# A change to a kernel

A Trainium2 kernel in raw Bass. Each change is traced through the code before it is run; then its result is given, and at the end why.

## The inputs

From the reference program:

~~~python
D_MODEL = 1024
BATCH = 1
SEQ = 256
DEPTH = 2
MEM_LEN = 256
DA_HEADS = 8
DA_HEAD_DIM = 64
DA_V_DIM = 2 * DA_HEAD_DIM
DA_WIDTH = DA_HEADS * DA_V_DIM
QK_WIDTH = DA_HEADS * 2 * DA_HEAD_DIM
LAMBDA_INIT_SCALE = 0.1
CONV_WIDTH = 512
CONV_K = 3
MEM_HEADS = 4
MEM_HEAD_DIM = 128
MEM_WIDTH = MEM_HEADS * MEM_HEAD_DIM
N_BRANCH = 3
ROPE_THETA = 10000.0
Q_BLOCK = 128
N_EXPERTS = 16
N_GROUPS = 4
EXPERTS_PER_GROUP = N_EXPERTS // N_GROUPS
TOP_K = 2
D_FF_EXPERT = 512
EXPERT_BLOCK = 128
LN_EPS = 1e-5
RMS_EPS = 1e-5
DEEPNORM_ALPHA = (2 * DEPTH) ** 0.25
DEEPNORM_BETA = (8 * DEPTH) ** -0.25
IN_SIZES = (QK_WIDTH, QK_WIDTH, DA_WIDTH, CONV_WIDTH, CONV_WIDTH, CONV_WIDTH, MEM_WIDTH, N_BRANCH * D_MODEL)
IN_COLS = sum(IN_SIZES)
IN_SPLITS = tuple(sum(IN_SIZES[:i + 1]) for i in range(len(IN_SIZES) - 1))
CTX_LEN = 256
GRID_W = 64
HEAD_DIM = 64
A_Q_HEADS = 6
A_KV_HEADS = 2
F_GROUPS = 4
F_GROUP_CH = 64
C_Q_HEADS = 6
C_KV_HEADS = 2
WINDOW = 128
NORM_EPS = 1e-6
def setup_inputs(seed=0):
    out = dict(first_inputs(seed))
    for name, value in second_inputs(seed + 1).items():
        if name != "x":
            out[name + "_2"] = value
    return out
def setup_inputs(seed=0):
    import zlib
    import numpy as np
    out = dict(_drawn_inputs(seed))
    spreads = {}
    factors = {'mem': 3.428,
     'lambda_q1': 8.0,
     'lambda_k1': 2.909,
     'lambda_q2': 6.58,
     'lambda_k2': 6.841,
     'diff_subln_g': 8.0,
     'w_mem_kv': 3.347,
     'w_br_mem': 3.481,
     'router_bias': 8.0,
     'b_ada_2': 3.621,
     'g_mix_2': 4.895,
     'q_norm_2': 8.0,
     'k_norm_2': 8.0,
     'sink_2': 8.0}
    for name, (base, spread) in spreads.items():
        noise = np.random.default_rng([zlib.crc32(name.encode()), seed]).standard_normal(out[name].shape)
        drawn = base * np.exp(spread * noise) if base else spread * noise
        out[name] = __import__('jax').numpy.asarray(drawn.astype(out[name].dtype))
    for name, factor in factors.items():
        out[name] = (out[name] * factor).astype(out[name].dtype)
    return out
~~~

## The kernel

This version passes the check below. Parts that the changes do not touch are left out, as marked.

~~~python
from contextlib import ExitStack, contextmanager
import math
import concourse.bass as bass
from concourse import mybir
ALU = mybir.AluOpType
ACT = mybir.ActivationFunctionType
F32 = mybir.dt.float32
I32 = mybir.dt.int32
AX_X = mybir.AxisListType.X
P = 128
D = 1024
DC = D // P
# ... lines 13 to 18 left out
CC = CONV // P
# ... lines 20 to 30 left out
KH = DC // 2
DOWN_PLACES = ((2, 0, 1, 5), (2, 1, 5, 0))
X_BANKS, CTX_TURN_BANKS = ((7, 0), (3, 2)), ((7, 6), (3, 2))
# ... lines 34 to 37 left out
LATE_SLOTS = [(2, 0, 1, 3, 4, 5)[i % 6] for i in range(3 + 2 + FU2 + 6)]
# ... lines 39 to 69 left out
class Counts:
    def __init__(self, engine):
        self.engine, self.k, self.loops = engine, {}, []
# ... lines 73 to 78 left out
    def next(self, name, n=1):
        self.k[name] = self.k.get(name, 0) + n
        return self.value(name)
    @contextmanager
    def loop(self, eng, n, name):
        key = f"{self.engine} {name}"
        steps = LOOP_STEPS.get(key, {})
        before = dict(self.k)
        with eng.Fori(0, n) as i:
            self.loops.append((i, steps))
            yield i
            self.loops.pop()
# ... lines 91 to 96 left out
def build(nc, a, out):
    ctx = ExitStack()
    with ctx:
# ... lines 100 to 111 left out
        s_loaded = [sem(f"slot{i}_loaded") for i in range(RING)]
        s_free = sem("slots_free")
        s_full = {"act": sem("psum_full_for_act"), "dve": sem("psum_full_for_dve")}
# ... lines 115 to 156 left out
        s_first = sem("first_product_copied")
# ... lines 158 to 182 left out
        ring = sb("ring", [P, RING, TILE])
# ... lines 184 to 189 left out
        before = sb("before", [P, P])
# ... lines 191 to 221 left out
        def view(start, *shape):
# ... lines 223 to 228 left out
            elif len(shape) == 3:
# ... lines 230 to 285 left out
        late_rows = view(6144, TC, D)
# ... lines 287 to 308 left out
        down_rows = [ff[:, 4 * i:4 * i + 4, 0:T] for i in range(2 * TC)]
# ... lines 310 to 322 left out
        bank = [banks[:, i, :] for i in range(8)]
# ... lines 324 to 326 left out
        def row_parts(ap):
            return ap.rearrange("p (q t) -> p q t", t=T)
# ... lines 329 to 331 left out
        def _(sp):
# ... lines 333 to 340 left out
            def tile(src, slot=None, start=0):
                s = at[0] % RING if slot is None else slot
# ... lines 343 to 346 left out
            for l in range(DEPTH):
# ... lines 348 to 381 left out
                if l == DEPTH - 1:
                    sp.wait_ge(s_ctx, 1)
                    for tc in range(TC):
                        sp.dma_start(XR[:, tc, :, T:2 * T], row_parts(a["ctx_2"][tc * P:tc * P + P, :])) \
# ... lines 386 to 422 left out
            late = list(LATE_SLOTS)
            for c in range(3):
                tile(a["w_in_2"][3 + c], late.pop(0))
            for c in range(2):
                tile(a["w_out_2"][2 + c], late.pop(0))
            for u in range(FU2):
                tile(a["w_ffn_2"][FU2 + u], late.pop(0))
            for b, (c0, kh) in enumerate(DOWN_BLOCKS):
                for half in range(2):
                    tile(a["w_down_late"][2 * b + half][:, 0:2 * kh * 512], late.pop(0))
# ... lines 433 to 473 left out
        def pairs2(l):
            us = []
            for kind in (0, 1):
                for hp in range(3):
                    for qb in range(TC):
                        us.append((kind, hp, qb, 0, 4))
                    if tokens2(l) > T:
                        for qb in range(TC, 2 * TC):
                            us.append((kind, hp, qb, TC, 2))
# ... lines 483 to 492 left out
        def _(pe):
# ... lines 494 to 498 left out
            def mm(out, weights, moving, start, stop, more=False):
                ins = nc.tensor.matmul(out, weights, moving, start=start, stop=stop)
                if unsent[0] and (more or not stop):
                    ins.then_inc(s_free, unsent[0])
                    unsent[0] = 0
                return ins
# ... lines 505 to 508 left out
            def free(b):
                if b in last:
                    pe.wait_ge(*last.pop(b))
# ... lines 512 to 527 left out
            def next_tile(slot=None):
                s = at[0] % RING if slot is None else slot
                at[0] += 1
                pe.wait_ge(s_loaded[s], C.next(f"loaded{s}", 16))
                return s
            def used(n=1):
                unsent[0] += n
            def slot(s, k, n):
                return ring[:, s, 0:k * n].rearrange("p (k n) -> p k n", k=k)
            def feature_product(w, chunk, src, nt, who, kc=DC, normed=False, turned=False):
                b = ring_bank(who)
                for k in range(kc):
                    if normed:
                        pe.wait_ge(s_norm, C.next("norm"))
                    if turned:
                        row_chunk(k)
# ... lines 544 to 554 left out
            def tile_features(src, nt, who, kc=DC, width=512, fresh=False):
                s = next_tile()
                for c in range(width // P):
                    if fresh and c == 0:
                        fresh_product(slot(s, kc, width))
                    else:
                        feature_product(slot(s, kc, width), c, src, nt, who, kc)
                used()
            def unit(src, sums, summed=0, between=None, last_but_one=None, kh=KH, width=512):
                if kh == KH:
                    wa, wb = (slot(next_tile(), DC, 512) for half in range(2))
                else:
                    w_ = slot(next_tile(), CC, D)
                    wa, wb = w_[:, :, 0:512], w_[:, :, 512:D]
                lo, hi, first, second = slice(0, kh), slice(kh, 2 * kh), slice(0, P), slice(P, T)
                n = C.next("unit_read", 6) - 6
                def product(b, rows, w):
                    free(b)
                    for c in range(0, 512, width):
                        for k in range(kh):
                            ins = mm(bank[b][:, c:c + width], rows[:, k, :], w[:, k, c:c + width],
                                     start=(k == 0), stop=(k == kh - 1), more=(c + width < 512))
                    return ins
# ... lines 578 to 582 left out
                product(0, src[:, lo, first], wa[:, lo, :]).then_inc(s_full["act"], 1)
                last[0] = (s_first, C.next("first"))
                handed(product(1, src[:, hi, first], wa[:, hi, :]), 1, 1)
# ... lines 586 to 589 left out
                handed(product(3, sums[:, 3 * kh:4 * kh, :], wb[:, hi, :]), 3, 4)
                tile_sum_ready()
                handed(product(5, sums[:, 0:kh, :], wa[:, lo, :]), 5, 5)
                tile_sum_ready()
                handed(product(2, sums[:, 2 * kh:3 * kh, :], wb[:, lo, :]), 2, 3)
                tile_sum_ready()
                handed(product(6, sums[:, 1 * kh:2 * kh, :], wb[:, hi, :]), 6, 2)
# ... lines 597 to 599 left out
                handed(product(4, src[:, hi, second], wa[:, hi, :]), 4, 6)
                used(2 if kh == KH else 1)
            def token_blocks(src):
                w = slot(next_tile(), CC, D)
# ... lines 604 to 677 left out
            def row_chunk(k):
# ... lines 679 to 682 left out
            def rows_turned(row, banks_):
                by_vector, by_act = banks_
                pe.wait_ge(s_late_rows_v, C.next("late_rows_v"))
                free(by_vector)
                for j in range(4):
                    ins = nc.tensor.transpose(bank[by_vector][:, j * P:j * P + P],
                                              row[:, 2 + j // 2, (j % 2) * P:(j % 2) * P + P], ident[:])
                ins.then_inc(s_full["dve"], 1)
                last[by_vector] = (s_late_norm_v, C.next("late_norm_v", KH))
                pe.wait_ge(s_late_rows_a, C.next("late_rows_a"))
                free(by_act)
                for j in range(4):
                    ins = nc.tensor.transpose(bank[by_act][:, j * P:j * P + P],
                                              row[:, j // 2, (j % 2) * P:(j % 2) * P + P], ident[:])
                ins.then_inc(s_full["act"], 1)
                last[by_act] = (s_late_norm_a, C.next("late_norm_a", KH))
            def expert_pair(pr, take, done):
# ... lines 700 to 709 left out
                for b, i in ((0, 0), (1, 2)):
                    free(b)
                    w = [slot(take(i + e), DC, FF1) for e in range(2)]
# ... lines 713 to 725 left out
                w = [slot(take(4 + e), FF1 // P, D) for e in range(2)]
# ... lines 727 to 742 left out
                pe.wait_ge(*last.pop(0))
                all_read()
            def expert_pairs():
                xg_copied, yex_copied = [], []
                def gather(pr):
# ... lines 748 to 755 left out
                    xg_copied.append((last[3], last[2]))
# ... lines 757 to 779 left out
                for pr in range(PAIRS):
# ... lines 781 to 784 left out
                    for b in (0, 1):
                        free(b)
                        w = [slot(next_tile(), DC, FF1) for e in range(2)]
# ... lines 788 to 811 left out
                    w = [slot(next_tile(), FF1 // P, D) for e in range(2)]
# ... lines 813 to 821 left out
                    yex_copied.append(last[6])
                def last_scatter():
                    scatter(PAIRS - 1)
                    pe.wait_ge(*last.pop(0))
                return more, last_scatter
            in2 = []
            def context_chunk(n):
                if n % 4 == 0:
                    in2.append(slot(next_tile(), DC, 512))
# ... lines 831 to 856 left out
            for half in range(2):
                pe.wait_ge(*x_copied[half])
                if half:
                    next_tile()
                for c, b in enumerate(FIRST_BANKS):
                    for k in range(4 * half, 4 * half + 4):
                        ins = mm(bank[b][:, 0:T], slot(0, DC, 512)[:, k, c * P:c * P + P], X[:, k, 0:T],
# ... lines 864 to 881 left out
            for l in range(DEPTH):
# ... lines 883 to 910 left out
                def partial_sums(t):
                    w = slot(next_tile(), DC, 512)
# ... lines 913 to 930 left out
                for s in range(len(UNITS1) + 3):
# ... lines 932 to 963 left out
                    if 0 <= s - 3 < len(UNITS1):
                        what, h, n = UNITS1[s - 3]
                        pe.wait_ge(*copied.pop(s - 3))
# ... lines 967 to 986 left out
                unit(oT, o_sums, summed=ROWS_SUMMED * l + 5, last_but_one=lambda: turned.append(turned_merged(0, 0)))
                w = []
                for tc in range(TC):
                    for t in range(2):
                        if tc == 0:
                            w.append(slot(next_tile(), DC, 512))
                        if tc == 0 and t == 1:
                            turned.append(turned_merged(1, 1))
                            turned.append(turned_merged(1, 0))
                        b = ring_bank("dve")
                        for k in range(DC):
                            if tc + t == 0 and k == 0:
                                pe.wait_ge(*turned[0])
                            if tc + t == 0 and k == 2:
                                turned.append(turned_merged(0, 1))
# ... lines 1002 to 1042 left out
                begun = (dict(C.k), dict(last), unsent[0])
# ... lines 1044 to 1047 left out
                with pe.Else():
                    C.k, unsent[0] = dict(begun[0]), begun[2]
                    last.clear()
                    last.update(begun[1])
# ... lines 1052 to 1080 left out
            def row_unit(weights, tokens, sums, kh, lo_ready=None, hi_ready=None, sums_ready=None, each_used=None,
                         after_second=None, after_fourth=None, after_fifth=None):
# ... lines 1083 to 1085 left out
                lo, hi = slice(0, kh), slice(kh, 2 * kh)
                n = C.next("unit_read", 6) - 6
                def product(b, rows, w, ready=None):
                    free(b)
                    for tc in range(TC):
                        for k in range(kh):
                            if ready and tc == 0:
                                ready(k)
                            ins = mm(bank[b][:, tc * T:tc * T + T], rows[:, k, tc * P:tc * P + P], w[:, k, :],
                                     start=(k == 0), stop=(k == kh - 1))
                    return ins
# ... lines 1097 to 1101 left out
                product(0, x_[:, lo, :], ll, lo_ready).then_inc(s_full["act"], 1)
                last[0] = (s_first, C.next("first"))
                handed(product(1, x_[:, hi, :], hl, hi_ready), 1, 1)
                if after_second:
                    after_second()
                if sums_ready:
                    sums_ready()
                handed(product(2, t4, hh), 2, 4)
# ... lines 1110 to 1112 left out
                handed(product(3, c_[:, lo, :], ll), 3, 3)
# ... lines 1114 to 1116 left out
                handed(product(4, t2, hh), 4, 2)
# ... lines 1118 to 1120 left out
                handed(product(5, t1, lh), 5, 5)
# ... lines 1122 to 1125 left out
                handed(product(6, c_[:, hi, :], hl), 6, 6)
                used()
            def mix_units(out_of, fourier_out):
# ... lines 1129 to 1134 left out
                    if k == 1:
                        pe.wait_ge(*out_of[1])
                for u in range(2):
                    w = slot(next_tile(3 + u), DC, 512)
                    quarters = (w[:, 0:KH, 0:T], w[:, KH:DC, 0:T], w[:, KH:DC, T:2 * T], w[:, 0:KH, T:2 * T])
                    row_unit(quarters, h2, (o_t1, o_t2, o_t4), KH, lo_ready=heads if u == 0 else None,
                             hi_ready=other_heads if u == 0 else None,
                             sums_ready=(lambda: pe.wait_ge(s_tsum, C.next("tsum"))) if u == 0 else None)
                for tc in range(TC):
                    rows_turned(mix_rows[tc], X_BANKS[tc])
            def down_units():
                for u, places in enumerate(DOWN_PLACES):
                    def quarter(s_):
                        start = down_late if s_ == 5 else 0
                        return ring[:, s_, start:start + FK2 * T].rearrange("p (k n) -> p k n", k=FK2)
                    def sums_ready():
                        next_tile(places[2])
                        next_tile(places[3])
                        if u == 0:
                            pe.wait_ge(s_tsum, C.next("tsum", FU2 - FU2 // 2))
                    def turned():
                        for tc in range(TC):
                            rows_turned(down_rows[tc], X_BANKS[tc])
                    if u == 0:
                        pe.wait_ge(s_ff_half, 2 * FU2 - 1)
                    next_tile(places[0])
                    row_unit([quarter(s_) for s_ in places], ff, (ff_t1, ff_t2, ff_t4), FK2,
                             hi_ready=lambda k: k == 0 and next_tile(places[1]), sums_ready=sums_ready, each_used=used,
                             after_second=(lambda: gain_row(down_diag[:, 0:8, :], (6, 7))) if u == 0 else None,
                             after_fourth=(lambda: gain_row(down_diag[:, 8:16, :], (6, 7))) if u == 0 else None,
                             after_fifth=turned if u else None)
# ... lines 1166 to 1172 stand in the diff
                            for k in range(KH):
                                if each and c == 0:
                                    each(k)
                                ins = mm(bank[b][:, c * T:c * T + T], weights[:, k, c * P:c * P + P], tokens[:, k, :],
                                         start=(k == 0), stop=(k == KH - 1))
# ... lines 1178 to 1190 stand in the diff
                        pe.wait_ge(s_tsum, C.next("tsum"))
                    full(gate_up(6, sum3, hc[:, 0:KH, :]), 6, "dve")
                    full(gate_up(4, w[:, 0:KH, 2 * P:4 * P], h_t1), 4, "dve")
                    if u:
                        full(gate_up(1, w[:, KH:DC, 0:2 * P], hx[:, KH:DC, :]), 1, "dve")
                    if u == 0:
                        pe.wait_ge(s_tsum, C.next("tsum"))
                    full(gate_up(3, w[:, KH:DC, 2 * P:4 * P], h_t4), 3, "dve")
                    pe.wait_ge(s_wsum, C.next("wsum"))
                    full(gate_up(2, sum4, hc[:, KH:DC, :]), 2, "dve")
                    used()
            def hidden_turned(u, tc):
                pe.wait_ge(s_late_hid, 2 * u + tc + 1)
                free(7)
                for j in range(LATE_UNITS[u][2]):
                    ins = nc.tensor.transpose(bank[7][:, j * P:j * P + P], late_hid[tc][:, j * P:j * P + P], ident[:])
# ... lines 1207 to 1213 stand in the diff
                    if begins:
                        free(b)
                    for k in range(kh):
                        if ready:
                            ready(k)
                        ins = mm(bank[b][:, 0:width], rows[:, k, :], w[:, k, :], start=(begins and k == 0),
                                 stop=(ends and k == kh - 1))
                    return ins
                def handed(ins, b, nth):
                    if ends:
                        ins.then_inc(s_full["dve"], 1)
# ... lines 1225 to 1232 stand in the diff
                    ins.then_inc(s_late_part, 1)
                if after_first:
                    after_first()
                handed(product(1, src[:, hi, first], wa[:, hi, :], hi_ready), 1, 1)
                if after_second:
                    after_second()
                pe.wait_ge(s_row_sums, summed)
                ins = product(3, sums[:, 3 * kh:4 * kh, :], wb[:, hi, :])
                handed(ins, 3, 3)
                if not ends:
                    ins.then_inc(s_late_part, 1)
                if after_third:
                    after_third()
                tile_sums(1)
                handed(product(5, sums[:, 0:kh, :], wa[:, lo, :]), 5, 5)
                tile_sums(2)
                handed(product(6, sums[:, kh:2 * kh, :], wb[:, hi, :]), 6, 2)
                handed(product(2, sums[:, 2 * kh:3 * kh, :], wb[:, lo, :]), 2, 4)
                tile_sums(1)
                handed(product(4, src[:, hi, second], wa[:, hi, :]), 4, 6)
            def late_tail(out_of, fourier_out):
                rows = h2[:, :, 0:T]
                def heads(k):
                    if k == 0:
                        pe.wait_ge(*out_of[0])
                    if k == 3:
                        pe.wait_ge(*fourier_out[0])
                def other_heads(k):
                    if k == 1:
                        pe.wait_ge(*out_of[1])
                wa, wb = (slot(next_tile(late.pop(0)), DC, 512) for half in range(2))
# ... lines 1264 to 1271 stand in the diff
                    else:
                        wb = ring[:, s, DC * width:2 * DC * width].rearrange("p (k n) -> p k n", k=DC)
# ... lines 1274 to 1283 stand in the diff
                    used(2 if width == 512 else 1)
                u = len(LATE_UNITS) - 1
                for b, (c0, kh) in enumerate(DOWN_BLOCKS):
                    wa, wb = (slot(next_tile(late.pop(0)), 2 * kh, 512) for half in range(2))
                    pe.wait_ge(s_late_ff, (4, 8, 12)[b])
                    late_unit(late_ff[:, c0:c0 + 2 * kh, :], ff_sums[b], wa, wb, kh, 512, ROWS_SUMMED * DEPTH + 3 + b, begins=(b == 0),
                              ends=(b == 2), after_first=(lambda: hidden_turned(u, 0)) if b == 0 else None,
                              after_second=(lambda: hidden_turned(u, 1)) if b == 0 else None)
                    used(2)
                release()
            late = list(LATE_SLOTS)
            for l in range(DEPTH):
                nt = tokens2(l)
                evicted = {}
                def turned_values(kind):
                    pe.wait_ge(*evicted[V_AT[kind]])
                    transposes([pj[:, V_AT[kind], k * P:k * P + P] for k in range(4)], ring_bank("act"), "act")
                for t in range(3):
                    w = slot(next_tile(late.pop(0)), DC, 512) if l else in2[t]
                    for c in range(4):
                        n = 4 * t + c
                        if l and n == 3:
                            for tc in range(TC):
                                rows_turned(down_rows[TC + tc], CTX_TURN_BANKS[tc])
                        feature_product(w, c, h2, proj_tokens(l, n) if l else T, "act", normed=(n + l == 0),
                                        turned=(l > 0 and n in (0, 3)))
                        evicted[n] = last[(turn["act"] - 1) % 2]
                        if l == DEPTH - 1 and n in (8, 9):
                            gain_row(gate_diag[n - 8], (0, 1))
                        if n == 4:
                            free(4)
                            for i in range(4):
# ... lines 1316 to 1355 left out
                for s in range(len(units) + 3):
# ... lines 1357 to 1379 left out
                    elif s == len(units):
# ... lines 1381 to 1395 left out
                    if 0 <= s - 3 < len(units):
                        kind, hp, qb, k0, n = units[s - 3]
                        b = HEADS_OUT[s % 2]
                        pe.wait_ge(*copied.pop(s - 3))
# ... lines 1400 to 1416 left out
        def _(act):
# ... lines 1418 to 1422 left out
            rows.append((stackA, 96, 8, a["g_final_2"].rearrange("(c p) -> c p", p=P)))
            rows.append((stackB, 0, 96, a["b_ada_2"].rearrange("l (c p) -> (l c) p", p=P)))
            rows.append((stackC, 0, 24, a["conv_w"].rearrange("l t (c p) -> (l t c) p", p=P)))
            rows.append((stackC, 24, 2, a["diff_subln_g"]))
            rows.append((stackC, 26, 8, a["c_2"].rearrange("a (c p) -> (a c) p", p=P)))
            rows.append((stackC, 34, 8, a["c_ctx_2"].rearrange("(c p) -> c p", p=P)))
# ... lines 1429 to 1476 left out
            def first_product():
                act.wait_ge(s_full["act"], C.next("full_act"))
                n = C.next("unit", 6)
                if n > 6:
                    act.wait_ge(s_unit_read, n - 10)
                nc.scalar.copy(unit_first, bank[0][:]).then_inc(s_first, 1)
# ... lines 1483 to 1545 left out
            for l in range(DEPTH):
# ... lines 1547 to 1559 left out
                first_product()
# ... lines 1561 to 1564 left out
                first_product()
                branch_gates()
                first_product()
                if l == 0:
                    first_product()
# ... lines 1570 to 1594 left out
                first_product()
# ... lines 1596 to 1598 left out
                first_product()
                branch_gates()
                first_product()
# ... lines 1602 to 1641 left out
                if l < DEPTH - 1:
                    first_product()
# ... lines 1644 to 1657 left out
            def row_first_copied(w=512):
                act.wait_ge(s_full["act"], C.next("full_act"))
                act.wait_ge(s_unit_read, C.next("unit", 6) - 10)
                nc.scalar.copy(first_p[:, 0:w], bank[0][:, 0:w]).then_inc(s_first, 1)
            def rows_normed(j, rows):
                act.wait_ge(s_late_rows, C.next("late_rows"))
                for tc in range(TC):
                    fn(rows[TC * j + tc], XR[:, tc, :, j * T:j * T + T], ACT.Square, accum_out=moments[:, tc, 0:1])
                act.drain()
                fn(rstd[:].unsqueeze(2), moments[:, :, 0:1], ACT.Sqrt, scale=1.0 / D,
                   bias=tiny[:, 62:63]).then_inc(s_late_root, 1)
                act.wait_ge(s_late_rstd, C.next("late_rstd"))
                for tc in range(TC):
                    fn(rows[TC * j + tc][:, 0:2, :], XR[:, tc, 0:2, j * T:j * T + T], ACT.Copy,
                       scale=rstd[:, tc:tc + 1]).then_inc(s_late_rows_a, 1)
            def row_chunks(j, banks_, l, shift):
                for tc in range(TC):
                    act.wait_ge(s_full["act"], C.next("full_act"))
                    b, t0 = banks_[tc][1], j * T + tc * P
                    for c in range(DC // 2):
                        fn(h2[:, c, t0:t0 + P], bank[b][:, c * P:c * P + P], ACT.Identity, scale=gmod[:, c, j:j + 1],
                           bias=ada[:, l, shift + c, j:j + 1]).then_inc(s_late_norm_a, 1)
            def seven_products():
                def first_copied():
                    act.wait_ge(s_full["act"], C.next("full_act"))
                    nc.scalar.copy(first_p, bank[0][:]).then_inc(s_first, 1)
# ... lines 1684 to 1686 left out
                rows_normed(0, mix_rows)
                row_chunks(0, X_BANKS, 0, 24)
                rows_normed(1, mix_rows)
                first_copied()
                row_chunks(1, CTX_TURN_BANKS, 0, 24)
# ... lines 1692 to 1713 left out
                rows_normed(0, down_rows)
                row_chunks(0, X_BANKS, 1, 0)
                rows_normed(1, down_rows)
            def late_tail():
                def row_root(tc):
                    act.wait_ge(s_late_rows, C.next("late_rows"))
                    fn(row_parts(late_rows[:, tc, :]), XR[:, tc, :, 0:T], ACT.Square, accum_out=moments[:, tc, 0:1])
# ... lines 1721 to 1723 left out
                def row_scaled(tc):
                    act.wait_ge(s_late_rstd, C.next("late_rstd"))
                    fn(row_parts(late_rows[:, tc, 0:512]), XR[:, tc, 0:2, 0:T], ACT.Copy,
# ... lines 1727 to 1732 left out
                def hidden_turned(u):
                    _, c0, n = LATE_UNITS[u]
                    for tc in range(TC):
                        act.wait_ge(s_full["act"], C.next("full_act"))
                        nc.scalar.copy(late_ff[:, c0:c0 + n, tc * P:tc * P + P],
                                       bank[7][:, 0:n * P].rearrange("p (k t) -> p k t", k=n)).then_inc(s_late_ff, 1)
# ... lines 1739 to 1749 left out
                for u, (width, _, _) in enumerate(LATE_UNITS):
                    if u:
                        row_first_copied(width)
                        hidden_turned(u - 1)
# ... lines 1754 to 1756 left out
                hidden_turned(len(LATE_UNITS) - 1)
# ... lines 1758 to 1774 left out
            for l in range(DEPTH):
# ... lines 1776 to 1787 left out
                for n in range(4):
                    if l and n == 3:
                        row_chunks(1, CTX_TURN_BANKS, l, 0)
# ... lines 1791 to 1841 left out
        def _(dve):
# ... lines 1843 to 1868 left out
            def row_sum(src, sums, i, kh=KH):
                lo, hi, first, second = slice(0, kh), slice(kh, 2 * kh), slice(0, P), slice(P, T)
                part_ = lambda i: sums[:, kh * i:kh * i + kh, :]
                a, b, op = ((src[:, lo, second], src[:, hi, second], ALU.add), (part_(0), src[:, lo, first], ALU.subtract),
                            (src[:, lo, first], src[:, lo, second], ALU.subtract),
                            (src[:, hi, first], part_(1), ALU.subtract))[i]
# ... lines 1875 to 1888 left out
            def unit(sa, dst, each=None, more=(), filler=(), kh=KH, second_filled=False):
# ... lines 1890 to 1894 left out
                dve.wait_ge(s_first, C.next("first"))
# ... lines 1896 to 1905 left out
                for do in filler:
# ... lines 1907 to 2044 left out
            for l in range(DEPTH):
                for dst, scale in ((qT, 0.125), (kT, 1.0)):
                    for h in range(HEADS):
                        if l == DEPTH - 1 and dst is qT and h == 4:
# ... lines 2049 to 2051 left out
                        if dst is qT and 1 <= h <= 4:
                            row_sum(X, x_sums1, h - 1)
                        if l == DEPTH - 1 and dst is qT and h == 6:
                            inverse(part[:, 0:T])
                        if l == DEPTH - 1 and dst is kT:
# ... lines 2057 to 2089 left out
                unit(UNIT_SLOTS[l][1], rows(gates), filler=(conv_summed,))
                dve.wait_ge(s_branch_gate, C.next("branch_gate", 2 * TC))
                unit(UNIT_SLOTS[l][2], rows(merged), each=conv_gated, filler=() if l else (lambda: memory_summed(0),), kh=CC // 2)
# ... lines 2093 to 2095 left out
                for s in range(len(UNITS1) + 3):
# ... lines 2097 to 2121 left out
                    if to_fold is not None:
# ... lines 2123 to 2162 left out
                unit(UNIT_SLOTS[l][4], rows(gates), more=(head_variances,),
                     filler=(lambda: head_norm(0), lambda: head_norm(1)))
# ... lines 2165 to 2171 left out
                unit(UNIT_SLOTS[l][5], rows(gates), filler=(heads_normed,))
# ... lines 2173 to 2264 left out
                begun = dict(C.k)
# ... lines 2266 to 2271 left out
                with dve.Else():
                    C.k = dict(begun)
# ... lines 2274 to 2291 left out
            def rms(nt, which, l, scale0, b=0):
                for c in range(DC):
                    if scale0 is not None:
# ... lines 2295 to 2297 left out
                for c in range(DC):
                    if scale0 is not None:
# ... lines 2300 to 2323 left out
            def modulation(l, which, scale0):
                for c in range(DC):
                    tsc(gmod[:, c, :], ada[:, l, scale0 + c, :], 1.0, lncol(which, l, c), ALU.add, ALU.mult)
            def row_gained(j, q, gains, y):
                drain()
                y2 = row_parts(y)
# ... lines 2330 to 2335 left out
            def rows_normed(j, rows):
                dve.wait_ge(s_late_root, C.next("late_root"))
                v.reciprocal(rstd[:], rstd[:])
                drain().then_inc(s_late_rstd, 1)
                for tc in range(TC):
                    tsc(rows[TC * j + tc][:, 2:4, :], XR[:, tc, 2:4, j * T:j * T + T], rstd[:, tc:tc + 1], None,
                        ALU.mult).then_inc(s_late_rows_v, 1)
            def row_chunks(j, banks_, l, shift):
                for tc in range(TC):
                    filled()
                    b, t0 = banks_[tc][0], j * T + tc * P
                    for c in range(DC // 2, DC):
                        tsc(h2[:, c, t0:t0 + P], bank[b][:, (c - 4) * P:(c - 3) * P], gmod[:, c, j:j + 1],
                            ada[:, l, shift + c, j:j + 1], ALU.mult, ALU.add).then_inc(s_late_norm_v, 1)
                C.next("late_norm_a", DC)
            def row_unit(u, weights, gains, loaded=None, gains_ready=(None, None), filler=None, x_done=None,
                         x_normed=None, c_done=None, x_turned=None):
                ll, hl, hh, lh = weights
                y = ctx_gate
                dve.wait_ge(s_first, C.next("first"))
                if loaded:
                    loaded()
                tt(ll, ll, lh, ALU.subtract)
                drain().then_inc(s_tile_sums, 1)
                tt(lh, lh, hh, ALU.add)
                drain().then_inc(s_tile_sums, 1)
                filled()
                tt(y, first_p, bank[1][:], ALU.add).then_inc(s_unit_read, 1)
                if gains_ready[0]:
                    gains_ready[0]()
                row_gained(0, 2 * u, gains[0], y)
                filled()
                tt(hh, hh, ll, ALU.subtract)
                drain().then_inc(s_tile_sums, 1)
                tt(hl, hl, hh, ALU.subtract)
                drain().then_inc(s_tile_sums, 1)
                if filler:
                    filler()
                filled()
                filled()
                tt(u_two, first_p, bank[4][:], ALU.add).then_inc(s_unit_read, 1)
                drain()
                tt(u_three, u_two, bank[3][:], ALU.add).then_inc(s_unit_read, 1)
                drain()
                tt(y, u_three, bank[2][:], ALU.add).then_inc(s_unit_read, 1)
# ... lines 2381 to 2395 stand in the diff
                if c_done:
                    drain().then_inc(s_late_rows, 1)
            def mix_units():
                x_, c_ = h2[:, :, 0:T], h2[:, :, T:2 * T]
                drain()
                tt(o_t1, c_[:, 0:KH, :], x_[:, 0:KH, :], ALU.subtract)
                drain()
                tt(o_t2, c_[:, KH:DC, :], o_t1, ALU.subtract)
                tt(c_[:, 0:KH, :], c_[:, KH:DC, :], c_[:, 0:KH, :], ALU.subtract)
                drain()
                tt(o_t4, x_[:, KH:DC, :], o_t2, ALU.subtract)
                drain().then_inc(s_tsum, 1)
                def early():
                    first_sums()
                    modulation(0, 5, 32)
                for u in range(2):
                    w = ring[:, 3 + u, :].rearrange("p (k n) -> p k n", k=DC)
                    quarters = (w[:, 0:KH, 0:T], w[:, KH:DC, 0:T], w[:, KH:DC, T:2 * T], w[:, 0:KH, T:2 * T])
                    row_unit(u, quarters, gain_rows, filler=None if u else early, x_done=u, c_done=u,
                             x_normed=(lambda: rows_normed(0, mix_rows)) if u else None)
                row_chunks(0, X_BANKS, 0, 24)
                rows_normed(1, mix_rows)
                filled()
                row_chunks(1, CTX_TURN_BANKS, 0, 24)
            def down_units():
                counts = {s_: before2 // RING + 1 + (FU2 + 2 - s_) // 3 if s_ < 3 else before2 // RING for s_ in (0, 1, 2, 5)}
                for u, places in enumerate(DOWN_PLACES):
                    for s_ in places:
                        counts[s_] += 1
                    needed = [(s_, 16 * counts[s_]) for s_ in places[2:]]
                    weights = []
                    for s_ in places:
                        start = down_late if s_ == 5 else 0
                        weights.append(ring[:, s_, start:start + FK2 * T].rearrange("p (k n) -> p k n", k=FK2))
# ... lines 2430 to 2442 stand in the diff
                hx, hc = h2[:, :, 0:T], h2[:, :, T:2 * T]
                fx, fc = ff[:, :, 0:T], ff[:, :, T:2 * T]
                pair = lambda b: bank[b][:].rearrange("p (c t) -> p c t", c=2)
                wide = lambda ap: ap.rearrange("p (c t) -> p c t", c=2)
                dve.wait_ge(s_free, RING + before2)
                for k in range(KH):
                    dve.wait_ge(s_late_norm_a, C.value("late_norm_a") - KH + k + 1)
                    drain()
                    tt(h_t1[:, k, :], hc[:, k, :], hx[:, k, :], ALU.subtract)
                    drain()
                    tt(h_t2[:, k, :], hc[:, k + KH, :], h_t1[:, k, :], ALU.subtract)
                    drain().then_inc(s_tsum, 1)
                tt(hc[:, 0:KH, :], hc[:, KH:DC, :], hc[:, 0:KH, :], ALU.subtract)
                drain().then_inc(s_tsum, 1)
                tt(h_t4, hx[:, KH:DC, :], h_t2, ALU.subtract)
                drain().then_inc(s_tsum, 1)
                for u in range(FU2):
                    c = 2 * u
                    dve.wait_ge(s_first, C.next("first"))
                    filled()
                    done(tt(u_two, first_p, bank[5][:], ALU.add))
                    drain()
                    filled()
                    done(tt(u_three, u_two, bank[6][:], ALU.add))
                    drain()
                    if u < FU2 - 1:
                        w = held(u + 1)
                        sums_but_last(w, unit_sums)
                    filled()
                    tt(fc[:, c:c + 2, :], wide(u_three), pair(4), ALU.add)
                    done(tt(u_two, u_two, bank[4][:], ALU.add))
# ... lines 2474 to 2506 left out
            def late_tail():
# ... lines 2508 to 2515 left out
                def late_unit(tiles, w, outs, second_filled=False, summed=None):
                    f, two, three, x_ = (ap[:, 0:w] for ap in (first_p, late_two, late_three, late_x))
                    product = lambda b: bank[b][:, 0:w]
                    dve.wait_ge(s_first, C.next("first"))
# ... lines 2520 to 2522 left out
                    outs(0, 0, f, product(1), add)
# ... lines 2524 to 2531 left out
                    tt(two, f, product(6), add).then_inc(s_unit_read, 1)
                    drain()
                    tt(x_, two, product(5), add)
                    drain()
                    outs(0, 1, x_, product(3), add)
                    filled()
                    tt(three, two, product(2), add).then_inc(s_unit_read, 1)
                    drain()
                    outs(1, 1, three, product(5), add)
                    filled()
                    outs(1, 0, three, product(4), sub)
                def gained(gains, tc, half, y):
# ... lines 2544 to 2547 left out
                    tt(x_, x_, row_parts(y), add)
# ... lines 2549 to 2552 left out
                def row_scaled(tc):
                    row_inverse(tc)
                    drain().then_inc(s_late_rstd, 1)
                    tsc(row_parts(late_rows[:, tc, 512:D]), x_part(tc, 1), rstd[:, tc:tc + 1], None, mult) \
# ... lines 2557 to 2570 left out
                tiles_of = lambda n: [ring[:, s_, n * i:n * i + n] for s_ in (slots.pop(0), slots.pop(0)) for i in range(2)]
# ... lines 2572 to 2591 left out
                for u, (w, _, _) in enumerate(LATE_UNITS):
# ... lines 2593 to 2617 left out
                    else:
                        s_ = slots.pop(0)
# ... lines 2620 to 2631 left out
                def ended(tc, half, a_, b_, op):
                    if (tc, half) == (1, 0):
# ... lines 2634 to 2636 left out
                        tt(x_part(1, 0), x_part(1, 0), row_parts(y), sub)
# ... lines 2638 to 2644 left out
                    if (tc, half) == (1, 1):
                        tt(late_three, late_three, part(gain_rows[1], 0), mult)
                        drain()
                        tt(x_part(1, 0), x_part(1, 0), row_parts(late_three), add)
# ... lines 2649 to 2651 left out
                for tc in range(TC):
                    row_inverse(tc)
                    stt(row_parts(out_tok[:, tc, :]), XR[:, tc, :, 0:T], rstd[:, tc:tc + 1], row_parts(final_gain),
# ... lines 2655 to 2660 left out
            for l in range(DEPTH):
                nt = tokens2(l)
                if l == 0:
                    rms(T, 4, 0, 8, 4)
                    drain()
                    for tc in range(TC):
                        tt(XR[:, tc, :, 0:T], row_parts(rows_gained[:, tc, :]), row_parts(ln_bias), ALU.add)
# ... lines 2668 to 2768 left out
def _down_quarters(np, w):
    tiles = []
    for u in range(2):
        for k0, n0 in ((0, 0), (FK2, 0), (FK2, T), (0, T)):
            q = w[k0:k0 + FK2, :, 512 * u + n0:512 * u + n0 + T]
            tiles.append(q.transpose(1, 0, 2).reshape(P, FK2 * T))
    return np.stack(tiles)
def _by_tile(np, name, w):
# ... lines 2777 to 2783 left out
    rows = k // P
    tiles = []
    for m in w:
        for c in range(0, n, width):
            for k0 in range(0, k // P, rows):
                t = m[k0:k0 + rows, :, c:c + width].transpose(1, 0, 2).reshape(P, -1)
                tiles.append(np.pad(t, ((0, 0), (0, rows * width - t.shape[1]))))
# ... lines 2791 to 2799 left out
def _down_blocks(np, down):
    rows = down.reshape(FC2, P, D).transpose(1, 0, 2)
    tiles = []
    for c0, kh in DOWN_BLOCKS:
        for half in range(2):
            t = rows[:, c0:c0 + 2 * kh, 512 * half:512 * half + 512].reshape(P, -1)
            tiles.append(np.pad(t, ((0, 0), (0, TILE - t.shape[1]))))
    return np.stack(tiles)
def kernel(**inputs):
# ... lines 2809 to 2815 left out
    inputs["w_ffn_2"] = _gates_and_ups(np, np.asarray(inputs.pop("w_gate_2")), np.asarray(inputs.pop("w_up_2")))
# ... lines 2817 to 2827 left out
~~~

## The check

Each version is built for the chip and then run in the instruction-level simulator with its race detector on. The run must end, and the outputs must be finite and agree with the reference within bounds. A version can fail by a data race, a semaphore race, a deadlock, NaN or inf, wrong values, a read of memory that it has not written, or a refusal by the build. The simulator fills memory that was never written with NaN and refuses most reads of bytes that still belong to an earlier tile. The race detector takes semaphore waits and drains, with what follows from them, as order. Queue order serves between TensorE's matmuls and transposes, except in the row-tile case below; on another engine it does not order a compute instruction's write after an earlier compute instruction's read, whatever the distance. It also counts as data races, when nothing orders them, two engines on one PSUM bank and 32-partition quadrant, reads included; two matmuls from different row tiles of one tiling mode into one bank and quadrant; and two Pool instructions in which different Q7 cores both read or both write the same 16 partitions, the cores being counted from each operand's start partition. A wait on an engine's compute instruction covers its earlier compute instructions. Most reads of SBUF or PSUM bytes last written under another tensor's name are refused, padding included.

## Change 1, to the kernel above

~~~diff
--- before.py
+++ after.py
@@ -1166,7 +1166,8 @@
             def seven_products():
                 hx, hc = h2[:, :, 0:T], h2[:, :, T:2 * T]
                 for u in range(FU2):
-                    w = slot(next_tile(u % 3), DC, 4 * P)
+                    if u != 1:
+                        w = slot(next_tile(u % 3), DC, 4 * P)
                     def gate_up(b, weights, tokens, each=None):
                         free(b)
                         for c in range(2):
@@ -1178,13 +1179,20 @@
                         return ins
                     sum2, sum3, sum4 = unit_sums if u else first_unit_sums
                     summed = (lambda: (s_tsum, C.next("tsum"))) if u == 0 else None
-                    gate_up(0, w[:, 0:KH, 0:2 * P], hx[:, 0:KH, :], row_chunk if u == 0 else None) \
-                        .then_inc(s_full["act"], 1)
-                    last[0] = (s_first, C.next("first"))
+                    def first_product(w_):
+                        gate_up(0, w_[:, 0:KH, 0:2 * P], hx[:, 0:KH, :], row_chunk if u == 0 and w_ is w else None) \
+                            .then_inc(s_full["act"], 1)
+                        last[0] = (s_first, C.next("first"))
+                    if u == 1:
+                        w = w_next
+                    else:
+                        first_product(w)
                     if u == 0:
                         full(gate_up(1, w[:, KH:DC, 0:2 * P], hx[:, KH:DC, :], lambda k: row_chunk(KH + k)), 1, "dve")
                         for tc in range(TC):
                             rows_turned(mix_rows[TC + tc], CTX_TURN_BANKS[tc])
+                        w_next = slot(next_tile(1), DC, 4 * P)
+                        first_product(w_next)
                     pe.wait_ge(s_wsum, C.next("wsum"))
                     full(gate_up(5, sum2, h_t2, (lambda k: pe.wait_ge(*summed())) if u == 0 else None), 5, "dve")
                     if u == 0:
@@ -1207,7 +1215,8 @@
                 ins.then_inc(s_full["act"], 1)
                 last[7] = (s_late_ff, 2 * u + tc + 1)
             def late_unit(src, sums, wa, wb, kh, width, summed, begins=True, ends=True,
-                          lo_ready=None, hi_ready=None, after_first=None, after_second=None, after_third=None):
+                          lo_ready=None, hi_ready=None, after_first=None, after_second=None, after_third=None,
+                          begun=False):
                 lo, hi, first, second = slice(0, kh), slice(kh, 2 * kh), slice(0, P), slice(P, T)
                 n = C.next("unit_read", 6) - 6 if ends else 0
                 def product(b, rows, w, ready=None):
@@ -1225,8 +1234,11 @@
                         last[b] = (s_unit_read, n + nth)
                 def tile_sums(count):
                     pe.wait_ge(s_tile_sums, C.next("tile_sums", count))
-                ins = product(0, src[:, lo, first], wa[:, lo, :], lo_ready)
-                if ends:
+                if not begun:
+                    ins = product(0, src[:, lo, first], wa[:, lo, :], lo_ready)
+                if begun:
+                    pass
+                elif ends:
                     ins.then_inc(s_full["act"], 1)
                     last[0] = (s_first, C.next("first"))
                 else:
@@ -1264,8 +1276,18 @@
                 late_unit(rows, late_sums, wa, wb, KH, 512, ROWS_SUMMED * DEPTH + 1, lo_ready=heads, hi_ready=other_heads)
                 used(2)
                 rows_turned(row_parts(late_rows[:, 0, :]), (7, 6))
+                s_next = []
+                def second_unit_begun():
+                    rows_turned(row_parts(late_rows[:, 1, :]), (7, 6))
+                    s_next.append(next_tile(late.pop(0)))
+                    free(0)
+                    for k in range(KH):
+                        ins = mm(bank[0][:], rows[:, k, 0:P], slot(s_next[0], DC, 512)[:, k, :],
+                                 start=(k == 0), stop=(k == KH - 1))
+                    ins.then_inc(s_full["act"], 1)
+                    last[0] = (s_first, C.next("first"))
                 for u, (width, c0, nc_) in enumerate(LATE_UNITS):
-                    s = next_tile(late.pop(0))
+                    s = s_next[0] if u == 1 else next_tile(late.pop(0))
                     wa = ring[:, s, 0:DC * width].rearrange("p (k n) -> p k n", k=DC)
                     if width == 512:
                         wb = slot(next_tile(late.pop(0)), DC, 512)
@@ -1274,10 +1296,10 @@
                     if u == 0:
                         late_unit(rows, late_sums, wa, wb, KH, width, ROWS_SUMMED * DEPTH + 2,
                                   lo_ready=row_chunk, hi_ready=lambda k: row_chunk(KH + k),
-                                  after_second=lambda: rows_turned(row_parts(late_rows[:, 1, :]), (7, 6)))
+                                  after_second=second_unit_begun)
                     elif width == 512:
                         late_unit(rows, late_sums, wa, wb, KH, width, ROWS_SUMMED * DEPTH + 2, after_first=lambda: hidden_turned(u - 1, 0),
-                                  after_second=lambda: hidden_turned(u - 1, 1))
+                                  after_second=lambda: hidden_turned(u - 1, 1), begun=(u == 1))
                     else:
                         late_unit(rows, late_sums, wa, wb, KH, width, ROWS_SUMMED * DEPTH + 2, after_second=lambda: hidden_turned(u - 1, 0),
                                   after_third=lambda: hidden_turned(u - 1, 1))
@@ -2381,15 +2403,19 @@
                 row_gained(0, 2 * u + 1, gains[0], y)
                 if x_done:
                     drain().then_inc(s_late_rows, 1)
+                if x_normed and x_turned:
+                    x_normed()
                 filled()
                 tt(y, u_three, bank[5][:], ALU.add)
                 if gains_ready[1]:
                     gains_ready[1]()
                 row_gained(1, 2 * u + 1, gains[1], y)
+                if x_normed and not x_turned:
+                    x_normed()
                 tt(u_two, u_two, bank[5][:], ALU.add).then_inc(s_unit_read, 1)
                 drain()
-                if x_normed:
-                    x_normed()
+                if x_turned:
+                    x_turned()
                 filled()
                 tt(u_two, u_two, bank[6][:], ALU.add).then_inc(s_unit_read, 1)
                 row_gained(1, 2 * u, gains[1], u_two)
@@ -2430,13 +2456,11 @@
                     def loaded():
                         for s_, n in needed:
                             dve.wait_ge(s_loaded[s_], n)
-                    def x_normed():
-                        rows_normed(0, down_rows)
-                        row_chunks(0, X_BANKS, 1, 0)
                     row_unit(u, weights, gain_rows, loaded=loaded, x_done=u, c_done=u,
                              gains_ready=(None, None) if u else (lambda: dve.wait_ge(s_gain_rows, 1),
                                                                 lambda: dve.wait_ge(s_gain_rows, 2)),
-                             filler=None if u else (lambda: modulation(1, 4, 8)), x_normed=x_normed if u else None)
+                             filler=None if u else (lambda: modulation(1, 4, 8)), x_normed=(lambda: rows_normed(0, down_rows)) if u else None,
+                             x_turned=(lambda: row_chunks(0, X_BANKS, 1, 0)) if u else None)
                 rows_normed(1, down_rows)
                 row_chunks(1, CTX_TURN_BANKS, 1, 0)
             def seven_products():
~~~

### Trace

1. The hunks, in order.
 - PE `seven_products`, top: the slot take is skipped for u=1.
 - The same loop: `first_product(w_)` wraps the bank 0 product. At u=0, after bank 1 and the context transposes, slot 1 is taken and its bank 0 product issued. It touches `s_loaded[1]`, `s_full["act"]` and `s_first`.
 - PE `late_unit`: a `begun` flag skips product 0.
 - PE `late_tail`: `second_unit_begun` turns row 1, pops a slot and fills bank 0 for unit 1. Unit 1 reuses that slot and passes `begun`.
 - DVE `row_unit`: `x_normed` moves earlier, and `x_turned` takes its old place.
 - DVE `down_units`: `rows_normed` becomes `x_normed`, `row_chunks` becomes `x_turned`.

2. First trips of PE `seven_products`. u=0 takes slot 0, waits in `free(0)`, writes bank 0 with `row_chunk`, adds 1 to act and sets `last[0]=(s_first,F+1)`. Bank 1 follows, adding one dve, then two transposes (banks 7,6 and 3,2), each adding one act and one dve. Then come slot 1, `free(0)` on F+1, bank 0, one act and `last[0]=F+2`. In `row_chunk if u == 0 and w_ is w`, `w_next` is another object, so no norm wait is repeated. The last trip is as before.

3. Does ACT see the same order? The old act increments were product 0, turn, turn, product 0 of u=1. The new ones are identical, since banks 5, 6, 4, 3, 2 go to "dve". `first_copied`, `row_chunks(1, CTX_TURN_BANKS…)` and the next copy match by count. DVE's fills keep their order too.

4. Can the second copy overwrite `first_p` while DVE still needs it for u=0? `first_copied` prints only a wait on `s_full["act"]`, and DVE reads `first_p` in `tt(u_two, first_p, bank[5][:], ALU.add)`, so this is the serious question. PE used to issue product 0 of u=1 after product 2 of u=0. The printed waits before that point are `s_tsum` (all incremented before DVE's loop), `s_wsum`, and the frees of 5, 6, 4, 3, 2. Banks 3 and 2 wait for normed context chunks; none printed waits for the read of bank 5 in unit 0. PE thus already could finish bank 0 of u=1 before that read.

5. The same holds in a middle trip: bank 2 of unit u waits on the bank's previous unit, and none of the printed waits names unit u's own reads. The order that protects `first_p` in the passing code must therefore lie in ACT's own loop (lines 1692 to 1713, left out), or in left-out sums. The printed PE waits do not supply it. An ACT-side order does not depend on when PE fills bank 0. The hidden lines decide this point, so some risk stays.

6. Is bank 0 itself safe? Its u=0 contents are copied by ACT before `s_first` reaches F+1, and PE waits for that. The transposes use banks 7, 6, 3 and 2. The new product reads `hx[:, 0:KH, :]`, whose chunks PE already waited for, while DVE's in-place change is on `hc`.

7. Can tile release block? `used()` of u=0 now leaves with the first matmul of bank 5 in u=1, after `s_wsum`. DVE's sums for u=1 need slot 1, which was loaded into a slot other than 0. Slot 0's refill is for u=3. The early `s_free` wait, `RING + before2`, precedes h_t1 and is served by releases sent before `seven_products`, unchanged. No cycle appears.

8. `late_tail`, unit 0. The late list goes 2,0,1,3,4,5 round: five tiles precede it, so unit 0 takes 5 and 2, and the early pop takes 0. Unit 1 then takes 1 for `wb`, as before. Slot 0's previous tile was the second w_in tile, long used. `(4, 8, 12)` for `s_late_ff` at two per unit means six units. The FU2 tiles are spread over them; whether unit 1 has width 512 rests on the left-out `LATE_UNITS`, though the width-512 branch is written for units with u≥1.

9. Operands there: `rows[:, k, 0:P]`, k=0..3, was waited for by `row_chunk` in product 0. Output is 512 fp32 columns, one bank. `free(0)` waits for the first copy. Act counts run turned row 1, bank 0, hidden 0, hidden 1, as ACT expects.

10. Is `first_p` safe here? `row_first_copied` waits `s_unit_read` at `C.next("unit", 6) - 10`, which is two reads into the preceding unit. The handed ranks are bank 1 first and bank 6 second, and `tt(two, f, product(6), add)` is the last printed use of f. That line holds the ACT copy back. DVE changes unit 1's tiles only after its `s_first` count, which follows product 0. `n` for unit 0 was taken before the early product, so its read counts stand.

11. `row_unit` for mix, u=1. `rows_normed(0)` now precedes the `u_two` addition from bank 5, delaying one `s_unit_read`. DVE waits `s_late_root`; ACT needs `s_late_rows`, already sent with a drain. PE's later waits stand behind but feed nothing ACT needs here.

12. `row_unit` for down, u=1. `rows_normed` writes `ff[:, 0:8, 0:T]`, the x half. Its readers are products 0 and 1, both seen complete by DVE's `s_first` and first `filled()`. Products 3 and 6 read c, and 2, 4 and 5 read separate sums. ACT's Square could write those rows from the same `s_late_rows` before the change too, so an alias with y or u_two would not be new. The internal drain precedes the scaled writes.

13. Fill order for down: PE issues 5, then turns, then 6. DVE consumes 5, two fills in `x_turned`, then 6. Turn banks 7, 0, 3, 2 need reads up to rank 4, all made before. The drain after `u_two` remains.

14. Forecast: no fault is established. The riskiest new access is ACT's early copy into `first_p`; in the tail `s_unit_read` closes it, and in `seven_products` the printed PE waits never guarded it, so the change removes none. A race there is the remaining possibility.

Verdict before the run: it passes the check (chance of passing: 80 in 100).

### Result

The version failed with a data race.

~~~text
RaceCondition: Single-core race (core 0)
READ(ring) without proper synchronization with prior op WRITE(ring) that updates slot1_loaded to 592, but this READ only waited on slot1_loaded >= 576. The prior op is SDMA packets on HWDGE queue of SP (qSPDynamicHW) engines 0,1,2,3,4,5,6,7,8,9,10,11,12,13,14,15 (#208 on engine 0).
Prior Instruction I-583 :  SP DMACopy wait:S[slots_free]>=201 out=[dt.float32@ring_set+4096:[[24576, 128], [1, 4096]]] in=[dt.float32@in_w_ffn_2_set+7340032:[[4096, 128], [1, 4096]]] queue=qSPDynamicHW mode=Copy oob_is_err=True cce_op=AluOpType.bypass single_packet=False ant_dge_precooked=True  update:S[slot1_loaded]+=16
Current Instruction I-13493 : DVE TensorTensor wait:S[first_product_copied]>=32 out=[dt.float32@ring_set:[[24576, 128], [1, 2048]]] in=[dt.float32@ring_set+4096:[[24576, 128], [1, 2048]], dt.float32@ring_set:[[24576, 128], [1, 2048]]] op=AluOpType.subtract 
~~~

## Trying a fix

The message has DVE subtract slot 1's first 2048 elements from or with slot 0's, after `s_first` >= 32, ordered only behind `slot1_loaded` >= 576; SP's load raises it to 592. In `LATE_SLOTS`, five tiles come first, unit 0 takes 5 and 2, and unit 1 takes 0 and 1, its `wa` and `wb`. PE used to wait for both loads before product 0, so the copy counted by `s_first` covered both for DVE. `second_unit_begun` waits only for slot 0 before that product; `wb` is taken after unit 0. The early issue therefore removed slot 1's cover. A repair can put that load wait before the early product; taking both tiles there keeps pop order and needs no DVE count. In `seven_products` the early unit has one tile, already awaited.

~~~diff
--- before.py
+++ after.py
@@ -1281,4 +1281,5 @@
                     rows_turned(row_parts(late_rows[:, 1, :]), (7, 6))
                     s_next.append(next_tile(late.pop(0)))
+                    s_next.append(next_tile(late.pop(0)))
                     free(0)
                     for k in range(KH):
@@ -1291,5 +1292,5 @@
                     wa = ring[:, s, 0:DC * width].rearrange("p (k n) -> p k n", k=DC)
                     if width == 512:
-                        wb = slot(next_tile(late.pop(0)), DC, 512)
+                        wb = slot(s_next[1] if u == 1 else next_tile(late.pop(0)), DC, 512)
                     else:
                         wb = ring[:, s, DC * width:2 * DC * width].rearrange("p (k n) -> p k n", k=DC)
~~~

PE now waits for slot 1 at 592 before the product whose copy releases DVE, restoring the lost order. Pops and load counts keep their sequence. The load's own wait, `slots_free` >= 201, likely needs only the third late tile released, well before unit 0, so no deadlock is expected. The change's other hunks came earlier in the run without a report; a later race in the tail that this one hid is the main risk. Chance of passing: 88 in 100.

The patched version passed the check.

The pass confirms that the missing wait for slot 1 was the fault, and this cures it; the patched version was not run on a chip. The early product and the rest of unit 0 now wait for slot 1 too. A DVE wait on `s_loaded[1]`, like `loaded` in `down_units`, could spare that. "The change's other hunks came earlier" is false of the `begun` hunks, which act in this tail. What `slots_free` needs was a guess at left-out lines.

## Why change 1 failed

The deciding rule, from the message and the Trainium skill's DMA page, is that a load's data has landed only at its full semaphore increment. A wait by PE serves DVE only when it stands before the signal that DVE takes. Before the change, both `next_tile` calls of a width-512 unit preceded its product 0, so DVE's wait on `s_first` carried both loads. The change left slot 1's wait behind the early product 0, so a chip could subtract with stale weights (not run).

The trace in hindsight. Step 10 stopped short: "DVE changes unit 1's tiles only after its `s_first` count, which follows product 0." That order holds, but the step took it as enough for both tiles, and after the change the count covers only slot 0's load.

Step 8 had the needed fact, "Unit 1 then takes 1 for `wb`, as before", but only the slot number was as before; the wait had moved behind product 0. The printed `tiles_of` pops two slots for DVE, and `late_unit` on DVE opens with the `s_first` wait, so the question of who waits for slot 1 was open to ask.

Step 14's "no fault is established" falls with step 10. Its remaining doubt, ACT's copy into `first_p` in `seven_products`, is not a fault the check finds: the patched version keeps those lines unchanged and passes.

To carry over. When a product is issued ahead of its unit and its semaphore also releases another engine, list every tile that engine then reads and check that a wait for each tile's load still stands before that product, or on the other engine before its read.
